# A change to a kernel

A Trainium2 kernel in raw Bass. Each change is traced through the code before it is run; then its result is given, and at the end why.

## The inputs

From the reference program:

~~~python
D_MODEL = 1024
BATCH = 1
SEQ = 2048
DEPTH = 2
DEC_BATCH = 8
DEC_SEQ = 1
PAST_LEN = 16384
PAGE_SIZE = 128
N_EVEN = (DEPTH + 1) // 2
N_ODD = DEPTH // 2
RMS_EPS = 1e-6
NORM_EPS = 1e-5
RET_HEADS = 4
RET_DK = D_MODEL // RET_HEADS // 2
RET_DV = D_MODEL // RET_HEADS
RET_QK_WIDTH = RET_HEADS * RET_DK
RET_V_WIDTH = RET_HEADS * RET_DV
RET_CHUNK = 128
ROPE_BASE = 10000.0
S5_GROUP = 16
S5_WIDTH = D_MODEL
S5_GROUPS = S5_WIDTH // S5_GROUP
S5_STATE = 64
S5_DT_MIN = 1e-3
S5_DT_MAX = 1e-1
HG_HEAD_DIM = 128
HG_WIDTH = D_MODEL
HG_HEADS = HG_WIDTH // HG_HEAD_DIM
HG_CHUNK = 64
MIX0_WIDTH = RET_V_WIDTH + S5_WIDTH
IN0_WIDTH = 2 * RET_QK_WIDTH + 2 * RET_V_WIDTH + 2 * S5_WIDTH
SPLIT0 = (RET_QK_WIDTH, 2 * RET_QK_WIDTH, 2 * RET_QK_WIDTH + RET_V_WIDTH,
          2 * RET_QK_WIDTH + 2 * RET_V_WIDTH, 2 * RET_QK_WIDTH + 2 * RET_V_WIDTH + S5_WIDTH)
IN1_WIDTH = 4 * HG_WIDTH
kernel_name = "retnet_s5_hgrn2_hybrid_step"
~~~

The reference program's inputs, by name, type and shape:

~~~text
x_prompt: float32 [1, 2048, 1024]
x_sample: float32 [8, 1, 1024]
state_ret: float32 [1, 8, 4, 128, 256]
state_s5_re: float32 [1, 8, 64, 64]
state_s5_im: float32 [1, 8, 64, 64]
state_hgrn: float32 [1, 8, 8, 128, 128]
norm_w: float32 [2, 1024]
final_norm_w: float32 [1024]
w_in0: float32 [1, 1024, 5120]
ret_gn_w: float32 [1, 1024]
s5_lam_re: float32 [1, 64, 64]
s5_lam_im: float32 [1, 64, 64]
s5_log_dt: float32 [1, 64]
s5_b_re: float32 [1, 64, 64, 16]
s5_b_im: float32 [1, 64, 64, 16]
s5_c_re: float32 [1, 64, 16, 64]
s5_c_im: float32 [1, 64, 16, 64]
s5_d: float32 [1, 1024]
s5_glu_w: float32 [1, 1024, 1024]
s5_glu_b: float32 [1, 1024]
w_out0: float32 [1, 2048, 1024]
w_in1: float32 [1, 1024, 4096]
hg_lower_bounds: float32 [2, 1024]
hg_norm_w: float32 [1, 1024]
w_out1: float32 [1, 1024, 1024]
~~~

## The kernel

This version passes the check below. Parts that the changes do not touch are left out, as marked.

~~~python
from contextlib import ExitStack, contextmanager
import concourse.bass as bass
from concourse import mybir
F32 = mybir.dt.float32
F32R = mybir.dt.float32r
ACT = mybir.ActivationFunctionType
ALU = mybir.AluOpType
P = 128
D = 1024
KD = D // P
T = 2048
NT = T // P
NS = 8
# ... lines 14 to 16 left out
CREDIT = 16
# ... lines 18 to 20 left out
NPAIR = NG // 2
GC = 16
NP = 64
HALF = T // 2
NTH = NT // 2
CHH = HALF // L8
UCH = NS + 1 + CHH + 1 + NS
YCH = UCH - NS - 1
XC = CHH + 1
# ... lines 30 to 37 stand in the diff
    shape = list(ap.shape)
    shape[axis] = n
    return ap.broadcast_to(shape)
def pipelined(eng, front, back, count=NT):
    front(0, 0, 0)
    with eng.Fori(0, count // 2 - 1) as i:
        front(i * 2 + 1, i, 1)
        back(i * 2, i, 0)
        front(i * 2 + 2, i + 1, 0)
        back(i * 2 + 1, i, 1)
    front(count - 1, count // 2 - 1, 1)
    back(count - 2, count // 2 - 1, 0)
@contextmanager
def semaphores(nc, tag):
    made = []
    def sem(name):
        made.append(nc.alloc_semaphore(name=f"{tag}_{name}"))
        return made[-1]
# ... lines 56 to 66 stand in the diff
    else:
        with eng.Fori(0, n) as i:
            body(i)
def project_s5(nc, a, x_in, z, y_dram, out_p, out_s):
# ... lines 71 to 73 left out
    IN = NS + 1 + CHH
    STEPS = 17
    EV, BLKS = 4, 6
    with ExitStack() as ctx:
        def sb(name, shape, dt=F32):
# ... lines 79 to 86 left out
        w_raw = [sb(f"w_raw{i}", [P, KD, P]) for i in range(2)]
        w_hi = [sb(f"w_hi{i}", [P, KD, P], F32R) for i in range(2)]
        w_lo = [sb(f"w_lo{i}", [P, KD, P], F32R) for i in range(2)]
        xt = [sb(f"xt{i}", [P, D]) for i in range(2)]
        xn = [sb(f"xn{i}", [P, D]) for i in range(2)]
# ... lines 92 to 97 left out
        room = shared[:]
# ... lines 99 to 125 left out
        mag8, cos8, sin8 = (sb(n, [P, NPAIR]) for n in ("mag8", "cos8", "sin8"))
        turn_re, turn_im = sb("turn_re", [P, NPAIR, XC]), sb("turn_im", [P, NPAIR, XC])
# ... lines 128 to 136 left out
        gs = [in_x(UP, 2, P) for _ in range(2)]
        u = [in_x(2 * UP, UCH) for _ in range(2)]
        h_stack = in_x(UP, 2, YCH)
        y = [[in_x(2, YCH) for _ in range(UP)] for _ in range(2)]
        m_re, m_im, h_in, h_turned = (in_x(UP, 2, XC) for _ in range(4))
        ps = ctx.enter_context(nc.psum_tensor("p0_psum", [P, 8, BLK], F32))
        const_ld, s5_ld = sem("const_ld"), sem("s5_ld")
        x_ld, w_ld = [sem(f"x_ld{i}") for i in range(4)], [sem(f"w_ld{i}") for i in range(2)]
# ... lines 145 to 151 stand in the diff
         ev_done, zeroed, waited) = (sem(n) for n in (
             "sq_done", "rms_done", "rstd_done", "eps_set", "xn_done", "tp_done", "hi_done", "lo_done", "w_hi_done",
             "w_lo_done", "blk_done", "ev_done", "zeroed", "waited"))
        slot_ld = [sem(f"slot_ld{i}") for i in range(2)]
        wt_st, k_st, g_st = ([sem(f"{n}_st{i}") for i in range(2)] for n in ("wt", "k", "g"))
        y_st = [sem(f"y_st{i}") for i in range(2)]
        zero_st, kmat_st, out_st = sem("zero_st"), sem("kmat_st"), sem("out_st")
        (chain, dt_done, mag_done, red_done, sin_done, setup_done, prod_done, wg_done, w_done, wt_mm, wt_done,
         k_mm, k_done, g_done, x_mm, step_done, hs_done, y_mm, y_done) = (
             sem(n) for n in ("chain", "dt_done", "mag_done", "red_done", "sin_done", "setup_done", "prod_done",
                              "wg_done", "w_done", "wt_mm", "wt_done", "k_mm", "k_done", "g_done", "x_mm",
                              "step_done", "hs_done", "y_mm", "y_done"))
        def tiles_of(hf):
            return [(t, NTH * hf + t, P) for t in range(NTH)] + ([(NTH, NT, NS)] if hf == 0 else [])
# ... lines 166 to 181 left out
        def stores_before(hf, s):
            return CREDIT + sum(store_units(h, k) for h in range(2) for k in range(s % 2, N_P0, 2) if (h, k) < (hf, s))
        block = ctx.enter_context(nc.Block())
        @block.sync
# ... lines 186 to 193 stand in the diff
                    sp.wait_ge(xn_done, no - 3)
                sp.dma_start(x_of(no)[0:n, :], x_in["x"][tile, :, :] if n == P else x_in["s"])\
                    .then_inc(x_ld[slot_of(no)], 16)
            load_x(0, *tiles_of(0)[0])
            sp.dma_start(wrow[:], a["norm_w"][0].unsqueeze(0).broadcast_to([P, D])).then_inc(const_ld, 16)
            load_x(0, *tiles_of(0)[1])
            sp.dma_start(ident[:], a["ident"]).then_inc(const_ld, 16)
            for t in tiles_of(0)[2:4]:
                load_x(0, *t)
            for par in range(2):
                sp.dma_start(w_raw[par][:], a["w_in0"][par]).then_inc(w_ld[par], 16)
            for t in tiles_of(0)[4:7]:
                load_x(0, *t)
# ... lines 207 to 209 left out
            for c in range(2):
                for q in range(2):
                    sp.dma_start(s_stack[c * NP:(c + 1) * NP, :, q, :], a["s5_s0"][q * NP:(q + 1) * NP, c, :, :])\
# ... lines 213 to 218 stand in the diff
            def load_unit(half, n, i, par):
                def at(n, per):
                    return slice(n * per, (n + 1) * per) if isinstance(n, int) else bass.ds(n * per, per)
# ... lines 222 to 229 left out
            def strips(hf, s0, n, job):
                def two(i):
                    for par in range(2):
                        s = i * 2 + (s0 + par)
                        sp.wait_ge(w_lo_done, i * 2 + (hf * N_P0 + s0 + par + 1))
                        if not (isinstance(i, int) and s0 + 2 * i + 2 == N_P0):
                            sp.dma_start(w_raw[par][:], a["w_in0"][i * 2 + (s0 + par + 2)]).then_inc(w_ld[par], 16)
                        elif hf == 0:
                            sp.dma_start(w_raw[par][:], a["w_in0"][par]).then_inc(w_ld[par], 16)
# ... lines 239 to 243 left out
                        if job == "setup":
                            for e in range(2):
                                j = i * 4 + (2 * (s0 - SETUP_0) + 2 * par + e)
                                sp.wait_ge(k_done, i * 4 + (2 * (s0 - SETUP_0) + 2 * par + e + 3))
                                sp.dma_start(kpad[bass.ds(i * 8 + 2 * (2 * (s0 - SETUP_0) + 2 * par + e), 2), :, P:2 * P]
                                             .rearrange("g ch x -> (g ch) x"), kt[e][:]).then_inc(k_st[e], 16)
                                sp.wait_ge(g_done, i * 4 + (2 * (s0 - SETUP_0) + 2 * par + e + 1))
                                sp.dma_start(g_dram[j], g_stack[e].rearrange("p q t o -> p q (t o)"))\
                                    .then_inc(g_st[e], 16)
# ... lines 253 to 263 left out
            def kmats():
                sp.wait_ge(zero_st, 16)
                for e in range(2):
                    sp.wait_ge(k_st[e], 16 * (NPAIR // 2) + CREDIT)
                    sp.wait_ge(g_st[e], 16 * (NPAIR // 2) + CREDIT)
                    sp.wait_ge(wt_st[e], 16 * (NPAIR // 2) + CREDIT)
                for r in range(L8):
# ... lines 271 to 281 stand in the diff
                    sp.wait_ge(k_done, NPAIR + 2)
                    sp.wait_ge(kmat_st, 16 * L8)
                strips(0, s0, n, job)
            sp.wait_ge(hs_done, NU + 1)
            sp.dma_start(out_s, s_new[:]).then_inc(out_st, 16)
            for t in tiles_of(1)[EARLY:]:
                load_x(1, *t)
            for s0, n, job in STRETCHES[1]:
                if job == "unit":
                    sp.wait_ge(xn_done, 2 * NTH + 1)
# ... lines 292 to 297 left out
            for par in range(2):
                sp.wait_ge(y_st[par], 64 * NU + CREDIT)
        @block.gpsimd
        def _(pool):
            for hf in range(2):
                with pool.Fori(0, N_P0 // 2) as i:
                    for par in range(2):
                        pool.wait_ge(w_ld[par], i * 16 + (16 * (N_P0 // 2) * hf + 16))
                        pool.wait_ge(blk_done, i * (6 - 2 * hf) + (blocks_before(hf, par) - (3, 2)[hf]))
                        pool.sem_inc(waited, 1)
                        pool.tensor_copy(w_hi[par][:], w_raw[par][:]).then_inc(w_hi_done, 1)
                        pool.wait_ge(w_hi_done, i * 2 + (N_P0 * hf + par + 1))
                        pool.tensor_tensor(w_lo[par][:], w_raw[par][:], w_hi[par][:].bitcast(F32),
                                           ALU.subtract).then_inc(w_lo_done, 1)
        @block.scalar
        def _(act):
            for par in range(2):
                act.sem_inc(stored[par], CREDIT)
                act.sem_inc(wt_st[par], CREDIT)
                act.sem_inc(y_st[par], CREDIT)
# ... lines 318 to 320 left out
            def square(hf, t, tile, n):
                no, par = no_of(hf, t), no_of(hf, t) % 2
                act.wait_ge(x_ld[slot_of(no)], 16 * loads_of(no))
                if hf == 0 and no >= 2:
                    act.wait_ge(tp_done, no - 1)
                if hf:
                    act.wait_ge(rstd_done, no - 1)
                junk = xn[par] if hf == 0 else unused
                act.activation(junk[0:n, :], x_of(no)[0:n, :], ACT.Square, scale=D ** -0.5,
                               accum_out=stat[par][0:n, 0:1]).then_inc(sq_done, 1)
                act.wait_ge(sq_done, no + 1)
                act.activation(stat[par][0:n, 1:2], stat[par][0:n, 0:1], ACT.Sqrt, bias=eps[0:n, :])\
                    .then_inc(rms_done, 1)
            def high(hf, t, tile, n):
                no, par = no_of(hf, t), no_of(hf, t) % 2
                act.wait_ge(tp_done, no + 1)
                if hf:
                    act.wait_ge(blk_done, blocks_before(0, N_P0 - 1) + (t * P + n - 1) // 344 + 1)
                act.activation(h_hi[:, :, t * P:t * P + n], tp_view(par, n), ACT.Copy).then_inc(hi_done, 1)
# ... lines 340 to 350 stand in the diff
                for front, back in zip(tiles[1:], tiles):
                    square(hf, *front)
                    high(hf, *back)
                high(hf, *tiles[-1])
            def evict(hf, s0, i, par):
                act.wait_ge(stored[par], i * store_units(hf, s0) + stores_before(hf, s0 + par))
                for b, (c0, n) in enumerate(HBLOCKS[hf]):
                    act.wait_ge(blk_done, i * (6 - 2 * hf) + (blocks_before(hf, s0 + par) + b + 1))
                    bank = ps[:, b if hf == 0 else 2 * par + b, :]
                    if s0 >= N_U:
                        act.activation(out_flat[par][:, c0:c0 + n], bank[:, 0:n], ACT.Copy).then_inc(ev_done, 1)
                        continue
                    n = min(HALF, c0 + n) - c0
                    o = out_buf[par][:, ::-1, NS + 1 + c0 // L8:NS + 1 + (c0 + n) // L8]
                    ins = act.activation(o.rearrange("p l c -> p c l"),
                                         bank[:, 0:n].rearrange("p (c l) -> p c l", l=L8), ACT.Copy)
                    if hf == 0 and b == 2:
                        act.activation(out_buf[par][:, 0, 0:NS], bank[:, n:n + NS], ACT.Copy)
                        ins = act.activation(out_buf[par][:, L8 - 1, UCH - NS:UCH], bank[:, n:n + NS], ACT.Copy)
                    ins.then_inc(ev_done, 1)
                if s0 < N_U:
                    return
                act.wait_ge(ev_done, i * (6 - 2 * hf) + (blocks_before(hf, s0 + par + 1) - BLKS + EV))
                k = bass.ds(i * 2 + (s0 + par - N_U), 1) if not isinstance(i, int) else \
                    slice(i * 2 + s0 + par - N_U, i * 2 + s0 + par - N_U + 1)
                act.dma_start(z["z"][hf * NTH:(hf + 1) * NTH, :, k, :].rearrange("t p s c -> p t (s c)"),
                              out_flat[par][:, 0:HALF].rearrange("p (t c) -> p t c", c=P)).then_inc(stored[par], 16)
                if hf == 0:
                    act.dma_start(z["zs"][:, k, :].rearrange("p s c -> p (s c)"), out_flat[par][:, HALF:COLS[0]])\
                        .then_inc(stored[par], 16)
            def strips(hf, s0, n, job):
                def two(i):
                    for par in range(2):
                        evict(hf, s0, i, par)
                        if job == "setup":
                            for e in range(2):
                                at = 2 * (s0 - SETUP_0) + 2 * par + e
                                act.wait_ge(wt_mm, i * 4 + (at + 1))
                                act.wait_ge(wt_st[e], i * 32 + (16 * (at // 2) + CREDIT))
# ... lines 390 to 392 left out
                                act.dma_start(wt_dram[i * 4 + at], wt[e]).then_inc(wt_st[e], 16)
                        if job == "unit":
                            act.wait_ge(y_mm, i * 2 + (NU * hf + par + 3))
                            act.wait_ge(y_st[par], i * 64 + (64 * (NU // 2) * hf + CREDIT))
# ... lines 397 to 409 left out
                                     .rearrange("o t c -> t o c"), y[par][jj][:, c, :]).then_inc(y_st[par], 16)
            act.wait_ge(eps_set, 1)
# ... lines 412 to 428 stand in the diff
                strips(1, s0, n, job)
            for par in range(2):
                act.wait_ge(stored[par], stores_before(1, N_P0 - 2 + par) + 16)
        @block.vector
        def _(dve):
            def normalise(hf, t, tile, n):
                no, par = no_of(hf, t), no_of(hf, t) % 2
                dve.wait_ge(rms_done, no + 1)
                dve.reciprocal(stat[par][0:n, 2:3], stat[par][0:n, 1:2]).then_inc(rstd_done, 1)
                dve.wait_ge(rstd_done, no + 1)
                dve.scalar_tensor_tensor(out=normed(no)[0:n, :], in0=x_of(no)[0:n, :],
                                         scalar=stat[par][0:n, 2:3], in1=wrow[0:n, :],
                                         op0=ALU.mult, op1=ALU.mult).then_inc(xn_done, 1)
            def low(hf, t, tile, n):
                no, par = no_of(hf, t), no_of(hf, t) % 2
                dve.wait_ge(hi_done, no + 1)
                cols = slice(t * P, t * P + n)
                dve.tensor_tensor(h_lo[:, :, cols], tp_view(par, n), h_hi[:, :, cols].bitcast(F32),
                                  ALU.subtract).then_inc(lo_done, 1)
# ... lines 448 to 458 stand in the diff
                for front, back in zip(tiles[1:], tiles):
                    normalise(hf, *front)
                    low(hf, *back)
                low(hf, *tiles[-1])
            dve.memset(eps[:], RMS_EPS).then_inc(eps_set, 1)
            for par in range(2):
                dve.memset(out_flat[par], 0.0)
                dve.memset(w_apart[par][:], 0.0)
                dve.sem_inc(k_st[par], CREDIT)
                dve.sem_inc(g_st[par], CREDIT)
            dve.memset(zeros[:], 0.0).then_inc(zeroed, 1)
            dve.sem_inc(k_done, 2)
# ... lines 471 to 473 left out
            def link(ins):
                links[0] += 1
                ins.then_inc(chain, 1)
                dve.wait_ge(chain, links[0])
# ... lines 478 to 493 left out
            dve.tensor_scalar(mabs[:], mabs[:], -1.0, PI / 2, ALU.mult, ALU.add).then_inc(red_done, 1)
# ... lines 495 to 526 left out
            dve.tensor_tensor(d_diag, bcast(d_in[:], 2, GC), bcast(diag[:], 1, NPAIR), ALU.mult)\
                .then_inc(setup_done, 1)
            dve.wait_ge(setup_done, 1)
            dve.tensor_copy(cos8[:], cos[:])
            dve.tensor_copy(sin8[:], sin[:])
            link(dve.tensor_copy(mag8[:], mag[:]))
            for _ in range(3):
                dve.tensor_tensor(t0[:], cos8[:], cos8[:], ALU.mult)
                dve.tensor_tensor(t1[:], sin8[:], sin8[:], ALU.mult)
                dve.tensor_tensor(turns[:], cos8[:], sin8[:], ALU.mult)
                link(dve.tensor_tensor(red[:], mag8[:], mag8[:], ALU.mult))
# ... lines 538 to 566 stand in the diff
            link(ins)
            for c in range(2):
# ... lines 569 to 574 stand in the diff
                    bcast(base[:, :, bass.ds(j, 1), :].rearrange("p c j h -> p c (j h)"), 2, L8),
                    bcast(bcast(power[:, bass.ds(j, 1), c, first:first + L8].rearrange("p j k -> p (j k)"), 1, 2), 3,
                          GC), ALU.mult)
# ... lines 578 to 585 left out
            def tables(j, i, par):
                dve.wait_ge(k_mm, j + 1)
                if not isinstance(j, int) or j:
                    dve.wait_ge(g_done, j)
# ... lines 590 to 599 left out
                dve.wait_ge(g_st[par], i * 16 + CREDIT)
                dve.wait_ge(prod_done, j * 3 + 3)
                for q in range(2):
                    rows = slice(q * NP, (q + 1) * NP)
                    dve.tensor_tensor(g_stack[par][0:NP, q], prod[0][rows, 0], prod[1][rows, 1], ALU.add)
                    ins = dve.tensor_tensor(g_stack[par][NP:P, q], prod[0][rows, 1], prod[1][rows, 0], ALU.subtract)
                ins.then_inc(g_done, 1)
            def take_k(j, i, par):
                dve.wait_ge(k_mm, j + 3)
                dve.wait_ge(k_st[par], i * 16 + CREDIT)
                dve.tensor_copy(kt[par][:, GC:P], ps[0:2 * GC, 6 + par, GC:P])
                dve.tensor_tensor(kt[par][:, 0:GC], ps[0:2 * GC, 6 + par, 0:GC],
                                  d_diag[:, bass.ds(j, 1), :].rearrange("p j o -> p (j o)"),
# ... lines 613 to 620 stand in the diff
                got = ps[:, 4:4 + UP, 0:2 * IN].rearrange("p j (c n) -> p j c n", c=2)
                re, im = bcast(turn_re[:, pairs, :], 2, 2), bcast(turn_im[:, pairs, :], 2, 2)
                done = [0]
# ... lines 624 to 652 left out
                for q in range(2):
# ... lines 654 to 656 left out
                    step(dve.tensor_tensor(h_stack[NP:P, :, q, 0:XC], m_re[rows, :, 1, :], m_im[rows, :, 0, :],
                                           ALU.add))
                step(dve.tensor_tensor(h_last[:, 0, pairs], m_re[:, :, 0, CHH], m_im[:, :, 1, CHH], ALU.subtract))
                step(dve.tensor_tensor(h_last[:, 1, pairs], m_re[:, :, 1, CHH], m_im[:, :, 0, CHH], ALU.add))
                assert done[0] == STEPS, done
                dve.tensor_copy(h_stack[:, :, :, XC:YCH], s_stack[:, pairs, :, :]).then_inc(hs_done, 1)
            def units(half):
# ... lines 664 to 673 stand in the diff
            units(0)
            prelude(1)
            units(1)
        @block.tensor
        def _(pe):
# ... lines 679 to 682 left out
            def turn_tiles(hf, first, last):
                for t, _, n in tiles_of(hf)[first:last]:
                    no, par = no_of(hf, t), no_of(hf, t) % 2
                    pe.wait_ge(xn_done, no + 1)
# ... lines 687 to 691 left out
                    ins.then_inc(tp_done, 1)
            def prelude(hf):
                if hf:
                    pe.wait_ge(y_done, NU + 1)
                turn_tiles(hf, 0, TURNED[hf][0])
            def strip(hf, s0, i, par):
                pe.wait_ge(w_lo_done, i * 2 + (N_P0 * hf + s0 + par + 1))
                for b, (c0, n) in enumerate(HBLOCKS[hf]):
                    if s0 == 0 and par == 0:
                        if b:
                            turn_tiles(hf, TURNED[hf][b - 1], TURNED[hf][b])
                        pe.wait_ge(lo_done, min(no_of(hf, (c0 + n + P - 1) // P), no_of(hf, len(tiles_of(hf)))))
# ... lines 704 to 732 left out
            def strips(hf, s0, n, job):
                def two(i):
                    for par in range(2):
# ... lines 736 to 740 left out
                        if job == "setup":
                            for e in range(2):
# ... lines 743 to 749 left out
                                pe.wait_ge(k_done, i * 4 + (at + 1))
# ... lines 751 to 758 left out
            for s0, n, job in STRETCHES[0]:
                if job == "unit":
                    pe.wait_ge(wt_done, NPAIR + 2)
                    pe.wait_ge(k_done, NPAIR + 2)
# ... lines 763 to 766 left out
def combine(nc, tag, mix, n_k, w_out, x_in, x_out, norm_w):
    with ExitStack() as ctx:
        def sb(name, shape, dt=F32):
# ... lines 770 to 784 left out
        wrow, xn = staging[0], staging[1:3]
        w_ld, m_ld = [sem(f"w_ld{i}") for i in range(len(slots))], [sem(f"m_ld{i}") for i in range(2)]
# ... lines 787 to 790 left out
        def tiles(eng, body, first=0):
# ... lines 792 to 797 left out
        def _(sp):
            for k in range(n_k):
                if k >= len(slots):
                    sp.wait_ge(w_lo_done, k - len(slots) + 1)
                sp.dma_start(slots[k % len(slots)], w_out[k * P:(k + 1) * P, :]).then_inc(w_ld[k % len(slots)], 16)
# ... lines 803 to 805 left out
            sp.dma_start(wrow[:], norm_w.unsqueeze(0).broadcast_to([P, D])).then_inc(const_ld, 16)
# ... lines 807 to 816 left out
        def _(pool):
            pool.sem_inc(m_lo_done, 2)
            def tile(t, i, par, n):
                pool.wait_ge(m_hi_done, t + 1)
                pool.tensor_tensor(m_lo[par][:, :, 0:n], m_raw[par][:, :, 0:n],
                                   m_hi[par][:, :, 0:n].bitcast(F32), ALU.subtract).then_inc(m_lo_done, 1)
            tiles(pool, tile)
        @block.tensor
        def _(pe):
# ... lines 826 to 849 left out
        def _(dve):
            dve.memset(eps[:], RMS_EPS).then_inc(eps_set, 1)
            for k in range(n_k):
                dve.wait_ge(w_hi_done, k + 1)
                dve.tensor_tensor(wo_lo[:, k, :], slots[k % len(slots)],
                                  wo_hi[:, k, :].bitcast(F32), ALU.subtract).then_inc(w_lo_done, 1)
            dve.sem_inc(sum_done, 2)
            dve.wait_ge(const_ld, 16)
            def tile(t, i, par, n):
                dve.wait_ge(mm_done, t + 3)
                dve.wait_ge(x_ld[par], i * 16 + 16)
                dve.wait_ge(stored[par], i * 16 + CREDIT)
                dve.tensor_tensor(xo[par][0:n, :], psum[0:n, par, :, :].rearrange("p h c -> p (h c)"),
                                  xi[par][0:n, :], ALU.add).then_inc(sum_done, 1)
# ... lines 864 to 871 left out
        def _(act):
            for par in range(2):
                act.sem_inc(stored[par], CREDIT)
                act.sem_inc(xn_st[par], CREDIT)
            for k in range(n_k):
                act.wait_ge(w_ld[k % len(slots)], 16 * (k // len(slots) + 1))
# ... lines 878 to 883 left out
            def high(t, i, par, n=P):
                act.wait_ge(m_ld[par], i * 16 + 16)
                act.wait_ge(mm_done, t + 1)
                act.activation(m_hi[par][:, :, 0:n], m_raw[par][:, :, 0:n], ACT.Copy).then_inc(m_hi_done, 1)
            def finish(t, i, par, n=P):
# ... lines 889 to 891 left out
                act.wait_ge(xn_st[par], i * 16 + CREDIT)
# ... lines 893 to 899 left out
                act.dma_start(dst, xn[par][0:n, :]).then_inc(xn_st[par], 16)
# ... lines 901 to 913 left out
            for done in (stored, xn_st):
                act.wait_ge(done[0], 16 * (NT // 2 + 1) + CREDIT)
                act.wait_ge(done[1], 16 * (NT // 2) + CREDIT)
def retention_glu(nc, a, z, y_dram, mix, out_p, out_s):
    gammas = [1.0 - 2.0 ** (-5.0 - h) for h in range(RH)]
    with ExitStack() as ctx:
        def sb(name, shape, dt=F32):
            return ctx.enter_context(nc.sbuf_tensor(f"rg_{name}", shape, dt))
        def two(name, shape, dt=F32):
# ... lines 923 to 935 left out
        w_raw, w_hi, w_lo = sb("w_raw", [P, 2, KD, P]), two("w_hi", [P, KD, P], F32R), two("w_lo", [P, KD, P], F32R)
# ... lines 937 to 949 left out
        ld, stored, w_ld, z_ld, g_stored = ([sem(f"{n}{i}") for i in range(2)] for n in (
# ... lines 951 to 986 left out
        def _(sp):
# ... lines 988 to 1004 left out
            def load_strip(g):
                if g >= 2:
                    sp.wait_ge(w_lo_done, g - 1)
                sp.dma_start(w_raw[:, g % 2], a["glu_w"][g % KD]).then_inc(w_ld[g % 2], 16)
            def load_gate(g):
# ... lines 1010 to 1012 left out
                sp.dma_start(zg[:, g % 2, 0:HALF].rearrange("p (t c) -> p t c", c=P),
                             z["z"][hf * NTH:(hf + 1) * NTH, :, s, :].rearrange("t p c -> p t c")).then_inc(z_ld[g % 2], 16)
# ... lines 1015 to 1080 left out
        def _(pool):
# ... lines 1082 to 1107 left out
            def split(g):
                par = g % 2
                pool.wait_ge(w_ld[par], 16 * (g // 2 + 1))
                if g >= 2:
                    pool.wait_ge(blk_done, block_no(g - 1, 0))
                pool.tensor_copy(w_hi[par][:], w_raw[:, par]).then_inc(w_hi_done, 1)
                pool.wait_ge(w_hi_done, g + 1)
                pool.tensor_tensor(w_lo[par][:], w_raw[:, par], w_hi[par][:].bitcast(F32), ALU.subtract)\
                    .then_inc(w_lo_done, 1)
# ... lines 1117 to 1133 left out
        def _(act):
# ... lines 1135 to 1156 left out
            def high(hf, r):
                act.wait_ge(y_ld[r % 4], 16 * ((KD * hf + r) // 4 + 1))
                for c0, c1, l, s in row_views(hf, r):
                    ins = act.activation(h_hi[:, r, c0:c1].rearrange("p (c t) -> p c t", t=l), s, ACT.Copy)
                    ins.then_inc(y_hi_done, 1)
# ... lines 1162 to 1202 left out
        def _(dve):
# ... lines 1204 to 1237 left out
            def low(hf, r):
                views = row_views(hf, r)
                dve.wait_ge(y_hi_done, 2 * min(KD * hf + r + 1, KD) + max(0, KD * hf + r + 1 - KD))
                for c0, c1, l, s in views:
                    ins = dve.tensor_tensor(h_lo[:, r, c0:c1].rearrange("p (c t) -> p c t", t=l), s,
                                            h_hi[:, r, c0:c1].bitcast(F32).rearrange("p (c t) -> p c t", t=l),
                                            ALU.subtract)
                ins.then_inc(y_lo_done, 1)
# ... lines 1246 to 1328 left out
            dve.tensor_scalar(k_nat[0][0:NS, :, :], ps_k[0:NS], float(P) ** -0.5, None, ALU.mult).then_inc(k_done, 1)
            dve.wait_ge(k_done, NT + 1)
# ... lines 1331 to 1342 left out
            for h in range(RH):
                dve.wait_ge(s_ld[h], 16)
                for c in range(NS // 2):
                    dve.wait_ge(kv_mm, h * (NS // 2) + c + 1)
                    s = s_state[h][:, 2 * c:2 * c + 2, :]
                    dve.scalar_tensor_tensor(out=s, in0=s, scalar=gammas[h],
                                             in1=ps_s[:, 2 * (c % 2):2 * (c % 2) + 2, :],
                                             op0=ALU.mult, op1=ALU.add).then_inc(kv_done, 1)
# ... lines 1351 to 1360 left out
        def _(pe):
# ... lines 1362 to 1373 left out
            def scores(t):
                pe.wait_ge(k_done, t + 1)
# ... lines 1376 to 1489 left out
def project_hgrn(nc, a, x_in, z, mix, out_p, out_s, x_out):
    SUB = 32
# ... lines 1492 to 1498 left out
    with ExitStack() as ctx:
        def sb(name, shape, dt=F32):
            return ctx.enter_context(nc.sbuf_tensor(f"p1_{name}", shape, dt))
        def two(name, shape, dt=F32):
# ... lines 1503 to 1505 left out
        w_raw, w_hi, w_lo = two("w_raw", [P, KD, P]), two("w_hi", [P, KD, P], F32R), two("w_lo", [P, KD, P], F32R)
        xt, xn, stat = two("xt", [P, D]), two("xn", [P, D]), two("stat", [P, 3])
# ... lines 1508 to 1511 left out
        e_b, top, tot, rtot, low, one_less, less_one = (sb("e_b", [P, 2, KD]), sb("top", [P, KD]), sb("tot", [P, KD]),
# ... lines 1513 to 1517 left out
        i_nat, k_nat, score, o_nat, square, log_f = (sb(n, [P, H4, P]) for n in (
# ... lines 1519 to 1538 left out
        w_ld, stored = ([sem(f"{n}{i}") for i in range(2)] for n in ("w_ld", "stored"))
# ... lines 1540 to 1568 left out
        def tiles_of(hf):
            return [(t, NTH * hf + t, P) for t in range(NTH)] + ([(NTH, NT, NS)] if hf == 0 else [])
# ... lines 1571 to 1602 left out
        def _(sp):
            def load_x(hf, t, tile, n):
                no = no_of(hf, t)
                if no >= 4:
                    sp.wait_ge(tp_done, no - 3)
                sp.dma_start(x_slot[no % 4][0:n, :], x_in["xn"][tile, :, :] if n == P else x_in["xns"])\
                    .then_inc(x_ld[no % 4], 16)
# ... lines 1610 to 1630 left out
            def strip(g):
                if g + 2 < N_STRIPS:
                    sp.wait_ge(w_lo_done, g + 1)
                    sp.dma_start(w_raw[g % 2][:], a["w_in1"][(g + 2) % N_P1]).then_inc(w_ld[g % 2], 16)
# ... lines 1635 to 1644 stand in the diff
                load_x(0, *t)
            for g in range(BEGIN):
# ... lines 1647 to 1680 left out
            for k in range(OUT + N_OUT):
# ... lines 1682 to 1687 left out
                for e in range(2):
# ... lines 1689 to 1696 left out
                    if e == 1:
                        if k == BEFORE_B + 1:
                            sp.dma_start(raw_d[:], z["zs"]).then_inc(d_ld, 16)
                            sp.wait_ge(tp_done, N_A + NTH)
# ... lines 1701 to 1706 left out
                        if k == OWN_END + 1:
# ... lines 1708 to 1711 left out
                            sp.dma_start(wrow[:], a["final_norm_w"].unsqueeze(0).broadcast_to([P, D])).then_inc(final_ld, 16)
# ... lines 1713 to 1740 left out
        def _(pool):
            def split(g):
                par = g % 2
                pool.wait_ge(w_ld[par], 16 * (g // 2 + 1))
                if g >= 2:
                    pool.wait_ge(blk_done, blocks_to(g - 1))
                pool.tensor_copy(w_hi[par][:], w_raw[par][:]).then_inc(w_hi_done, 1)
                pool.wait_ge(w_hi_done, g + 1)
                pool.tensor_tensor(w_lo[par][:], w_raw[par][:], w_hi[par][:].bitcast(F32), ALU.subtract)\
                    .then_inc(w_lo_done, 1)
# ... lines 1751 to 1771 left out
            def own_gates():
# ... lines 1773 to 1779 left out
                pool.tensor_tensor(own_f, own_f, rows(low), ALU.add).then_inc(f_done, 1)
# ... lines 1781 to 1783 left out
            def split_mixed(c):
# ... lines 1785 to 1790 left out
                pool.tensor_tensor(m_lo[c % 2][:, :, 0:n], m_raw[c % 2][:, :, 0:n], m_hi[c % 2][:, :, 0:n].bitcast(F32),
                                   ALU.subtract).then_inc(m_lo_done, 1)
            def weights(rows):
# ... lines 1794 to 1801 stand in the diff
                for e in range(2):
                    if slot(k, e) is not None and slot(k, e) + 1 < N_STRIPS:
                        split(slot(k, e) + 1)
# ... lines 1805 to 1817 left out
        def _(act):
            def high(hf, t, tile, n):
                no, par = no_of(hf, t), no_of(hf, t) % 2
                act.wait_ge(tp_done, no + 1)
                if hf:
                    act.wait_ge(blk_done, blocks_to(N_P1 - 1) + (t * P + n - 1) // 344 + 1)
                act.activation(h_hi[:, :, t * P:t * P + n], tp_view(hf, par, n), ACT.Copy).then_inc(hi_done, 1)
            def prelude(hf):
                for t in tiles_of(hf):
                    high(hf, *t)
# ... lines 1828 to 1854 left out
            def turned_keys(n):
                act.wait_ge(kt_mm, n + 1)
                act.activation(k_nat[:], ps_s, ACT.Copy).then_inc(k_done, 1)
# ... lines 1858 to 1866 left out
            def exps(n):
# ... lines 1868 to 1873 left out
                for j in range(NSUB):
                    k = k_ref[par][:, j, :, 0:SUB * (j + 1)]
# ... lines 1876 to 1884 stand in the diff
                act.wait_ge(o_copied, HH)
                for h in range(HH):
                    ins = act.activation(square[0:NS, h % H4, :], o_all[:, h, :], ACT.Square, scale=P ** -0.5,
# ... lines 1888 to 1923 left out
        def _(dve):
            def lower(hf, t, tile, n):
# ... lines 1926 to 1928 left out
                dve.tensor_tensor(h_lo[:, :, cols], tp_view(hf, par, n), h_hi[:, :, cols].bitcast(F32),
                                  ALU.subtract).then_inc(lo_done, 1)
            def prelude(hf):
                for t in tiles_of(hf):
                    lower(hf, *t)
            def evict(g, blocks):
                if g is None:
                    return
                hf, par = half_of(g), g % 2
                for b, (c0, n) in enumerate(HBLOCKS[hf]):
                    if b not in blocks:
                        continue
                    if b == 0 and g >= 2:
                        dve.wait_ge(stored[par], store_count(g))
                    dve.wait_ge(blk_done, blocks_to(g) + b + 1)
                    dve.tensor_copy(out_buf[par][:, c0:c0 + n], ps[:, b, 0:n])\
                        .then_inc(ev_done, 1)
            links = [0]
            def link(ins):
                links[0] += 1
                ins.then_inc(chain, 1)
                dve.wait_ge(chain, links[0])
# ... lines 1951 to 1963 left out
            def relative(n):
# ... lines 1965 to 1972 left out
                split = c[:].rearrange("p h (j s) -> p (h j) s", s=SUB)
                dve.tensor_tensor(q_ref[par][:].rearrange("p h (j s) -> p (h j) s", s=SUB), split,
                                  bcast(split[:, :, MID], 2, SUB), ALU.subtract).then_inc(rel_done, 1)
                for j in range(NSUB):
                    m = SUB * (j + 1)
                    dve.tensor_tensor(k_ref[par][:, j, :, 0:m], bcast(c[:, :, SUB * j + MID], 2, m),
                                      c[:, :, 0:m], ALU.subtract).then_inc(rel_done, 1)
# ... lines 1980 to 2007 left out
            def queries(n):
                par = n % 2
# ... lines 2010 to 2019 stand in the diff
            link(dve.tensor_tensor(e_b[:], e_b[:], bcast(rtot[:], 1, 2), ALU.mult))
            link(dve.tensor_tensor(low[:], e_b[:, 0], e_b[:, 1], ALU.add))
            link(dve.tensor_tensor(low[:], low[:], e_b[:, 0], ALU.subtract))
            link(dve.tensor_scalar(less_one[:], low[:], -1.0, None, ALU.add))
            dve.tensor_scalar(one_less[:], low[:], -1.0, 1.0, ALU.mult, ALU.add).then_inc(low_done, 1)
# ... lines 2025 to 2048 left out
            def add_own(h, c):
# ... lines 2050 to 2052 left out
                dve.tensor_tensor(s, s, ps_kv, ALU.add).then_inc(kv_done, 1)
# ... lines 2054 to 2065 left out
            def add_out(c):
# ... lines 2067 to 2071 left out
                dve.tensor_tensor(xo[par][0:n, :], ps[0:n, 2 * par:2 * par + 2, :].rearrange("p h c -> p (h c)"),
                                  xi[par][0:n, :], ALU.add).then_inc(sum_done, 1)
# ... lines 2074 to 2090 left out
            for k in range(OUT + N_OUT + 1):
# ... lines 2092 to 2127 left out
                evict(slot(k, 1), (2,))
                if k == LAST_STRIP:
                    weights(range(4, KD))
                if out_tile(k - 1) is not None:
                    norm_out(k - 1 - OUT)
# ... lines 2133 to 2142 stand in the diff
                        pe.wait_ge(lo_done, no - 1)
                    for k in range(KD):
                        ins = pe.transpose(tp_view(hf, par, n)[:, k, :], x_slot[no % 4][0:n, k * P:(k + 1) * P],
                                           ident[0:n, 0:n])
                    ins.then_inc(tp_done, 1)
            def strip(g):
                if g is None:
                    return
                hf, s, par = half_of(g), g % N_P1, g % 2
                pe.wait_ge(w_lo_done, g + 1)
                for b, (c0, n) in enumerate(HBLOCKS[hf]):
# ... lines 2154 to 2159 stand in the diff
                        pe.wait_ge(ev_done, before)
                    bank = ps[:, b, 0:n]
# ... lines 2162 to 2190 left out
            def outputs(n):
                par = n % 2
                pe.wait_ge(k_done, n + 1)
# ... lines 2194 to 2217 left out
            def turn_own(h):
                if h == 0:
                    pe.wait_ge(dk_done, 1)
                    pe.wait_ge(lo_done, N_A + NTH)
# ... lines 2222 to 2248 left out
            def out_part(c, half):
# ... lines 2250 to 2259 left out
                for k in range(KD):
                    for j, (m, w) in enumerate(((m_hi, wo_hi), (m_hi, wo_lo), (m_lo, wo_hi))):
                        ins = pe.matmul(ps[0:n, 2 * par + half, :], m[par][:, k, 0:n],
                                        w[:, k, half * BLK:(half + 1) * BLK],
# ... lines 2264 to 2275 stand in the diff
                if 0 <= k - 1 < N_HG:
                    turn_k(k - 1)
# ... lines 2278 to 2299 left out
        return nc.dram_tensor(name, shape, F32, kind="Internal").ap()
# ... lines 2301 to 2333 left out
        "w_in1": by_group(strips(f("w_in1")[0])), "hg_bounds": f("hg_lower_bounds").reshape(2, KD, P).transpose(2, 0, 1),
# ... lines 2335 to 2386 left out
~~~

## The check

Each version is built for the chip and then run in the instruction-level simulator with its race detector on. The run must end, and the outputs must be finite and agree with the reference within bounds. A version can fail by a data race, a semaphore race, a deadlock, NaN or inf, wrong values, a read of memory that it has not written, or a refusal by the build. The simulator fills memory that was never written with NaN and refuses most reads of bytes that still belong to an earlier tile. The race detector takes semaphore waits and drains, with what follows from them, as order. Queue order serves between TensorE's matmuls and transposes, except in the row-tile case below; on another engine it does not order a compute instruction's write after an earlier compute instruction's read, whatever the distance. It also counts as data races, when nothing orders them, two engines on one PSUM bank and 32-partition quadrant, reads included; two matmuls from different row tiles of one tiling mode into one bank and quadrant; and two Pool instructions in which different Q7 cores both read or both write the same 16 partitions, the cores being counted from each operand's start partition. A wait on an engine's compute instruction covers its earlier compute instructions. Most reads of SBUF or PSUM bytes last written under another tensor's name are refused, padding included.

## Change 1, to the kernel above

~~~diff
--- before.py
+++ after.py
@@ -30,8 +30,7 @@
 COLS = (HALF + NS, HALF)
 HBLOCKS = (((0, 344), (344, 344), (688, 344)), ((0, 512), (512, 512)))
 N_U, N_P0 = KD, 40
-STRETCHES = (((0, 2, None), (2, 2, None), (4, 2, None), (6, 2, "setup"), (8, 14, "setup"), (22, 2, None),
-              (24, 16, "unit")),
+STRETCHES = (((0, 2, None), (2, 2, None), (4, 4, "setup"), (8, 12, "setup"), (20, 4, None), (24, 16, "unit")),
              ((0, 2, None), (2, 6, None), (8, 2, None), (10, 16, "unit"), (26, 12, None), (38, 2, None)))
 def bcast(ap, axis, n):
     ap = ap.unsqueeze(axis)
@@ -56,11 +55,10 @@
     yield sem
     nc.clear_and_free_semaphores(made)
     nc.all_engine_barrier()
-SETUP_0 = 6
-NORM_B = 22
+SETUP_0 = 4
 UP = 2
 NU = NPAIR // UP
-TURNED = ((5, 7, 9), (6, 8))
+TURNED = ((5, 7, 9), (4, 8))
 def rounds(eng, n, body):
     if n == 1:
         body(0)
@@ -145,7 +143,8 @@
         a_slots = [xt[0][:], xt[1][:], turn_re[:].rearrange("p j c -> p (j c)")[:, 0:D],
                    turn_im[:].rearrange("p j c -> p (j c)")[:, 0:D]]
         b_slots = [xt[0][:], xt[1][:], xn[0][:], xn[1][:]]
-        unused = room[:, 2 * D:3 * D]
+        spare, bt_room = [room[:, 4256 + i * D:4256 + (i + 1) * D] for i in range(4)], room[:, 2 * D:3 * D]
+        unused = room[:, 6400:6400 + D]
         EARLY = 4
         stored = [sem(f"stored{i}") for i in range(2)]
         (sq_done, rms_done, rstd_done, eps_set, xn_done, tp_done, hi_done, lo_done, w_hi_done, w_lo_done, blk_done,
@@ -186,8 +185,10 @@
         def _(sp):
             def load_x(hf, t, tile, n):
                 no = no_of(hf, t)
-                if hf and t < EARLY:
-                    sp.wait_ge(setup_done, 2)
+                if hf and t < 2:
+                    sp.wait_ge(xn_done, (NTH + 1, NTH - 2)[t])
+                elif hf and t < EARLY:
+                    sp.wait_ge(tp_done, (NTH + 1, NTH)[t - 2])
                 elif hf:
                     sp.wait_ge(tp_done, no - EARLY + 1)
                 elif no >= 4:
@@ -213,6 +214,8 @@
                         .then_inc(s5_ld, 16)
             for t in tiles_of(0)[7:]:
                 load_x(0, *t)
+            for t in tiles_of(1)[:EARLY]:
+                load_x(1, *t)
             sp.wait_ge(zeroed, 1)
             sp.dma_start(kpad[:, :, 0:P].rearrange("(j g) ch x -> (g ch) j x", g=2), bcast(zeros[:], 1, NPAIR))\
                 .then_inc(zero_st, 16)
@@ -271,11 +274,7 @@
                     sp.dma_start(kmat[:, r * GC:(r + 1) * GC, :], kpad[:, :, (r + 1) * GC:(r + 1) * GC + P])\
                         .then_inc(kmat_st, 16)
             for s0, n, job in STRETCHES[0]:
-                if s0 == NORM_B:
-                    for t in tiles_of(1)[:EARLY]:
-                        load_x(1, *t)
                 if job == "unit":
-                    sp.wait_ge(xn_done, NTH + 1 + EARLY)
                     kmats()
                     for par in range(2):
                         sp.wait_ge(stored[par], stores_before(0, N_U + par))
@@ -340,11 +339,11 @@
             def prelude(hf):
                 tiles = tiles_of(hf)
                 if hf:
-                    high(hf, *tiles[0])
-                    for front, back in zip(tiles[EARLY:], tiles[1:]):
-                        square(hf, *front)
-                        high(hf, *back)
-                    for t in tiles[NTH + 1 - EARLY:]:
+                    for t in tiles[:EARLY]:
+                        high(hf, *t)
+                    for t in tiles[EARLY:]:
+                        square(hf, *t)
+                    for t in tiles[EARLY:]:
                         high(hf, *t)
                     return
                 square(hf, *tiles[0])
@@ -412,17 +411,17 @@
             prelude(0)
             act.wait_ge(s5_ld, 16 * N_S5)
             act.activation(dt_[:], log_dt[:], ACT.Exp).then_inc(dt_done, 1)
+            act.wait_ge(zeroed, 1)
+            evict(0, 0, 0, 0)
             act.wait_ge(chain, 1)
             act.activation(mag[:], t0[:], ACT.Exp).then_inc(mag_done, 1)
             act.wait_ge(red_done, 2)
             act.activation(sin[:], red[:], ACT.Sin)
             act.activation(cos[:], mabs[:], ACT.Sin).then_inc(sin_done, 1)
-            act.wait_ge(zeroed, 1)
-            for s0, n, job in STRETCHES[0]:
-                if s0 == NORM_B:
-                    act.wait_ge(setup_done, 2)
-                    for t in tiles_of(1)[:EARLY]:
-                        square(1, *t)
+            for t in tiles_of(1)[:EARLY]:
+                square(1, *t)
+            evict(0, 0, 0, 1)
+            for s0, n, job in STRETCHES[0][1:]:
                 strips(0, s0, n, job)
             prelude(1)
             for s0, n, job in STRETCHES[1]:
@@ -448,11 +447,11 @@
             def prelude(hf):
                 tiles = tiles_of(hf)
                 if hf:
-                    low(hf, *tiles[0])
-                    for front, back in zip(tiles[EARLY:], tiles[1:]):
-                        normalise(hf, *front)
-                        low(hf, *back)
-                    for t in tiles[NTH + 1 - EARLY:]:
+                    for t in tiles[:EARLY]:
+                        low(hf, *t)
+                    for t in tiles[EARLY:]:
+                        normalise(hf, *t)
+                    for t in tiles[EARLY:]:
                         low(hf, *t)
                     return
                 normalise(hf, *tiles[0])
@@ -538,29 +537,7 @@
                 dve.tensor_tensor(cos8[:], t0[:], t1[:], ALU.subtract)
                 dve.tensor_scalar(sin8[:], turns[:], 2.0, None, ALU.mult)
                 link(dve.tensor_copy(mag8[:], red[:]))
-            dve.memset(turn_re[:, :, 0], 1.0)
-            dve.memset(turn_im[:, :, 0], 0.0)
-            dve.tensor_copy(turn_re[:, :, 1], cos8[:])
-            link(dve.tensor_copy(turn_im[:, :, 1], sin8[:]))
-            def further(k, jl, jn):
-                shape = [P, jn, k]
-                ta, tb, tc, td = (o[:, 0:jn * k].rearrange("p (j k) -> p j k", k=k) for o in (xt[0], xt[1], xn[0], xn[1]))
-                js, near, far = slice(jl, jl + jn), slice(1, k + 1), slice(k + 1, 2 * k + 1)
-                at_re = turn_re[:, js, k:k + 1].broadcast_to(shape)
-                at_im = turn_im[:, js, k:k + 1].broadcast_to(shape)
-                dve.tensor_tensor(ta, turn_re[:, js, near], at_re, ALU.mult)
-                dve.tensor_tensor(tb, turn_im[:, js, near], at_im, ALU.mult)
-                dve.tensor_tensor(tc, turn_re[:, js, near], at_im, ALU.mult)
-                link(dve.tensor_tensor(td, turn_im[:, js, near], at_re, ALU.mult))
-                dve.tensor_tensor(turn_re[:, js, far], ta, tb, ALU.subtract)
-                link(dve.tensor_tensor(turn_im[:, js, far], tc, td, ALU.add))
-            k = 1
-            while k < CHH:
-                for part in range(max(1, k * NPAIR // D)):
-                    jn = min(NPAIR, D // k)
-                    further(k, part * jn, jn)
-                k *= 2
-            s_tmp = xt[0][:, 0:2 * NPAIR * NS].rearrange("p (c j n) -> p c j n", c=2, n=NS)
+            s_tmp = bt_room[:, 0:2 * NPAIR * NS].rearrange("p (c j n) -> p c j n", c=2, n=NS)
             for c in range(2):
                 dve.tensor_tensor(s_new[:, c], s_old[:, c], bcast(l_same[:, c, :], 2, NS), ALU.mult)
                 ins = dve.tensor_tensor(s_tmp[:, c], s_old[:, 1 - c], bcast(l_swap[:, c, :], 2, NS), ALU.mult)
@@ -569,6 +546,8 @@
                 ins = dve.tensor_tensor(s_new[:, c], s_new[:, c], s_tmp[:, c], ALU.add)
             ins.then_inc(setup_done, 1)
             dve.wait_ge(setup_done, 2)
+            for t in tiles_of(1)[:EARLY]:
+                normalise(1, *t)
             def power_products(j, base, first, tmp, c):
                 return dve.tensor_tensor(
                     tmp[c],
@@ -613,8 +592,33 @@
                                   ALU.add).then_inc(k_done, 1)
             pipelined(dve, tables, take_k, NPAIR)
             take_k(NPAIR - 1, NPAIR // 2 - 1, 1)
-            for t in tiles_of(1)[:EARLY]:
-                normalise(1, *t)
+            for e in range(2):
+                dve.wait_ge(wt_st[e], 16 * (NPAIR // 2) + CREDIT)
+                dve.wait_ge(g_st[e], 16 * (NPAIR // 2) + CREDIT)
+            dve.wait_ge(k_done, NPAIR + 2)
+            dve.wait_ge(g_done, NPAIR)
+            dve.memset(turn_re[:, :, 0], 1.0)
+            dve.memset(turn_im[:, :, 0], 0.0)
+            dve.tensor_copy(turn_re[:, :, 1], cos8[:])
+            link(dve.tensor_copy(turn_im[:, :, 1], sin8[:]))
+            def further(k, jl, jn):
+                shape = [P, jn, k]
+                ta, tb, tc, td = (o[:, 0:jn * k].rearrange("p (j k) -> p j k", k=k) for o in spare)
+                js, near, far = slice(jl, jl + jn), slice(1, k + 1), slice(k + 1, 2 * k + 1)
+                at_re = turn_re[:, js, k:k + 1].broadcast_to(shape)
+                at_im = turn_im[:, js, k:k + 1].broadcast_to(shape)
+                dve.tensor_tensor(ta, turn_re[:, js, near], at_re, ALU.mult)
+                dve.tensor_tensor(tb, turn_im[:, js, near], at_im, ALU.mult)
+                dve.tensor_tensor(tc, turn_re[:, js, near], at_im, ALU.mult)
+                link(dve.tensor_tensor(td, turn_im[:, js, near], at_re, ALU.mult))
+                dve.tensor_tensor(turn_re[:, js, far], ta, tb, ALU.subtract)
+                link(dve.tensor_tensor(turn_im[:, js, far], tc, td, ALU.add))
+            k = 1
+            while k < CHH:
+                for part in range(max(1, k * NPAIR // D)):
+                    jn = min(NPAIR, D // k)
+                    further(k, part * jn, jn)
+                k *= 2
             def unit(half, i, par):
                 base, pairs = i * (2 * STEPS) + (NU * half + par) * STEPS + 1, bass.ds(i * (2 * UP) + UP * par, UP)
                 at = i * 2 + (NU * half + par)
@@ -664,10 +668,6 @@
                 with dve.Fori(0, NU // 2) as i:
                     for par in range(2):
                         unit(half, i, par)
-            for e in range(2):
-                dve.wait_ge(wt_st[e], 16 * (NPAIR // 2) + CREDIT)
-                dve.wait_ge(g_st[e], 16 * (NPAIR // 2) + CREDIT)
-            dve.wait_ge(k_done, NPAIR + 2)
             link(dve.memset(h_in[:, :, :, 0], 0.0))
             dve.sem_inc(step_done, 1)
             dve.sem_inc(hs_done, 1)
@@ -1635,10 +1635,12 @@
                 if g:
                     store_strip(g - 1)
             sp.dma_start(ident[:], a["ident"]).then_inc(ident_ld, 16)
-            for t in tiles_of(0)[:4]:
+            for t in tiles_of(0)[:2]:
                 load_x(0, *t)
-            for par in range(2):
-                sp.dma_start(w_raw[par][:], a["w_in1"][par]).then_inc(w_ld[par], 16)
+            sp.dma_start(w_raw[0][:], a["w_in1"][0]).then_inc(w_ld[0], 16)
+            for t in tiles_of(0)[2:4]:
+                load_x(0, *t)
+            sp.dma_start(w_raw[1][:], a["w_in1"][1]).then_inc(w_ld[1], 16)
             for d, s in ((causal, "causal"), (eye8, "eye8"), (bounds, "hg_bounds"), (head_w, "hg_norm_w")):
                 sp.dma_start(d[:], a[s]).then_inc(const_ld, 16)
             for t in tiles_of(0)[4:]:
@@ -1794,8 +1796,8 @@
                 for r in rows:
                     pool.wait_ge(wo_ld[wo_slot(r)], 16)
                     pool.tensor_copy(wo_hi[:, r, :], wo_raw[r]).then_inc(wo_hi_done, 1)
+            split(0)
             pool.wait_ge(const_ld, 16 * N_CONST)
-            split(0)
             for g in range(BEGIN):
                 split(g + 1)
             for k in range(OUT + N_OUT):
@@ -1876,9 +1878,9 @@
                     act.wait_ge(rel_done, n * PIECES + (j + 3))
                     act.activation(k, k, ACT.Exp).then_inc(expk_done, 1)
             act.wait_ge(eps_set, 1)
+            prelude(0)
             act.wait_ge(chain, 2)
             act.activation(e_b[:], bounds[:], ACT.Exp).then_inc(eb_done, 1)
-            prelude(0)
             act.wait_ge(low_done, 1)
             log_gates(0)
             def square_own():
@@ -2010,10 +2012,10 @@
                 dve.wait_ge(expq_done, n + 1)
                 dve.tensor_tensor(q_ref[par][:], q_ref[par][:], raw[par][:, 0:H4, :], ALU.mult).then_inc(qref_done, 1)
             dve.memset(eps[:], RMS_EPS).then_inc(eps_set, 1)
+            prelude(0)
             dve.wait_ge(const_ld, 16 * N_CONST)
             link(dve.tensor_tensor(top[:], bounds[:, 0], bounds[:, 1], ALU.max))
             link(dve.tensor_tensor(bounds[:], bounds[:], bcast(top[:], 1, 2), ALU.subtract))
-            prelude(0)
             dve.wait_ge(eb_done, 1)
             link(dve.tensor_tensor(tot[:], e_b[:, 0], e_b[:, 1], ALU.add))
             link(dve.reciprocal(rtot[:], tot[:]))
@@ -2133,10 +2135,10 @@
         @block.tensor
         def _(pe):
             pe.wait_ge(ident_ld, 16)
-            def prelude(hf):
+            def prelude(hf, first, last):
                 if hf:
                     pe.wait_ge(ev_done, blocks_to(N_P1))
-                for t, _, n in tiles_of(hf):
+                for t, _, n in tiles_of(hf)[first:last]:
                     no, par = no_of(hf, t), no_of(hf, t) % 2
                     pe.wait_ge(x_ld[no % 4], 16 * (no // 4 + 1))
                     if t >= 2:
@@ -2154,6 +2156,8 @@
                     if s == 0 and hf:
                         pe.wait_ge(lo_done, N_A + NTH)
                     elif s == 0:
+                        if b:
+                            prelude(0, TURNED[0][b - 1], TURNED[0][b])
                         pe.wait_ge(lo_done, min(no_of(hf, (c0 + n + P - 1) // P), no_of(hf, len(tiles_of(hf)))))
                     before = blocks_to(g - 1) + b + 1 if g else 0
                     if before:
@@ -2264,12 +2268,12 @@
                                         start=(k == 0 and j == 0), stop=(k == KD - 1 and j == 2))
                 if half:
                     ins.then_inc(mm_done, 1)
-            prelude(0)
+            prelude(0, 0, TURNED[0][0])
             for g in range(BEGIN):
                 strip(g)
             for k in range(OUT + N_OUT):
                 if k == BEFORE_B:
-                    prelude(1)
+                    prelude(1, 0, NTH)
                 strip(slot(k, 0))
                 if out_tile(k) is not None:
                     out_part(k - OUT, 0)
~~~

### Trace

1. Hunks, in order.
- STRETCHES[0]: setup strips move from 6..21 to 4..19. SETUP_0 becomes 4, NORM_B goes, TURNED[1] becomes (4, 8).
- Buffers: `spare` = room[4256:8352], four slices of 1024; `bt_room` = room[2048:3072]; `unused` = room[6400:7424].
- SP `load_x` for half 1: new waits on xn_done and tp_done. Its first four calls move ahead of the kpad zero store, and the SP wait `xn_done, NTH + 1 + EARLY` goes.
- ACT and DVE `prelude(1)`: four highs/lows, four squares/normalises, four highs/lows.
- ACT: strip 0 evicted before mag, early squares after Sin, then strip 1.
- DVE: `s_tmp` moves from xt[0] to bt_room, normalise(1, 0..3) moves ahead of the tables, and the turn tables move behind take_k with temporaries in spare.
- project_hgrn: x and w loads interleaved; `split(0)` before const_ld; ACT and DVE `prelude(0)` moved earlier; PE transposes 5, 6 and 7, 8 placed inside strip 0.

2. Setup counts. NG = 64 gives NPAIR = 32. Strips 4..7 give pair indices 2*(s0-4)+2*par+e = 0..3 at i=0 and 4..7 at i=1. The stretch at 8 starts at index 8, and with i=5 it ends at 20+8+3 = 31. Thus 32 pairs are covered once. The stretch (4,4) ends at strip 7, so `s0 >= N_U` does not change inside it. Total strips: 2+2+4+12+4+16 = 40.

3. Is a u-strip inside a Fori new? Half 1 already has (2, 6, None), with `i` a loop value and strips below 8. ACT `evict` waits `i * store_units(hf, s0)` and `i * 6`, both linear in the stretch. The SP store lines are left out.

4. Do the early x loads overwrite live hf0 tiles? a_slots and b_slots share xt[0], xt[1]. Half-0 tiles 0, 4, 8 use slot 0 and 1, 5 use slot 1. The waits 9 and 6 mean tiles 8 and 5 are normalised, which fits b slots 0 and 1 for t=0 and 1. Slots xn[0] and xn[1] hold normalised tiles 8 and 7; tp_done 9 and 8 mean PE has read them. Squares of these tiles precede through rms_done. This assumes `x_of` counts half-1 slots from t, whose lines are left out; the wait values agree with that. The load into each x_ld slot follows a met wait on its earlier count, so the semaphore is unambiguous.

5. Can SP deadlock at `tp_done, 9`? Tiles 7 and 8 are turned inside PE strip 0, before its third block. PE needs w_lo_done 1, whose w_raw[0] was requested earlier, and lo_done from the hf0 preludes. The s5 loads are also before this wait. No cycle.

6. ACT order. `evict(0,0,0,0)` needs zeroed (now waited first) and PE's three blocks. Squares no=9, 10 need rstd_done 8, 9, met by half 0. Square no=11 needs 10, which is DVE normalise(1, 0), after setup_done 2. DVE needs dt_done, mag_done and sin_done, all issued by ACT before the squares. Square no=12 needs 11, one normalise later. PE may stall on strip 1's eviction, but no printed DVE setup wait ahead of these normalises needs strip 1. The ACT loop starts at STRETCHES[0][1:], so strips 0 and 1 are not evicted twice.

7. stat reuse: square writes column 0 and Sqrt writes column 1; the previous reader of column 1 is the reciprocal covered by rstd_done no-1. Column 2 belongs to DVE. Closed.

8. Does `unused` meet DVE temporaries? Before the tables, DVE waits rms_done up to 13, so all four early junk writes have landed before tables or `further` touch 6400..7424. s_tmp takes 2*32*8 = 512 elements at 2048..2559, apart from `unused`. Whether other setup data occupies either region is in lines left out. Previously, junk writes at 2048..3071 came at strip 22, after all wt_mm, so that history does not show that the region is dead at setup_done 1. The question stays open.

9. Spare. Each temporary is at most jn*k = 1024 elements (k=32: 32*32; k=64: two parts of 16*64). Before the first write DVE waits wt_st, g_st, k_done 34 and g_done 32, so wt and g stores, the last product reads and take_k are over. Inside `further`, link after td orders the products before the sums, and link after turn_im covers the earlier turn_re instruction too. The next call's writes to ta..td therefore follow their reads. The Vector page of the Trainium skill says DRAIN does not make a read-after-write safe; these waits do.

10. Does the removed SP xn_done wait expose gs or u loads to spare? The listed unit buffers add to gs 1024, u 1168, h_stack 548, y 1096, then m_re, m_im, h_in, h_turned 4*516 = 2064. 4256+2064 = 6320, just below 6400, which suggests spare begins at m_re, leaving gs and u below it; the base offset is in lines left out. m_re..h_turned are DVE work, and the h_in memset follows the final link. SP still waits all k_st, g_st and wt_st, so table stores are finished. The wait's other role, ordering the early junk writes before the unit loads, is now held by normalise before the tables.

11. turn_re and turn_im are a slots 2 and 3, whose last hf0 tiles 6 and 7 are normalised long before. cos8 and sin8 are separate tensors. The first unit reads turns only after the last link.

12. Half-1 prelude. PE turns tiles 0..3, and block 0 (columns 0..511) waits lo_done no_of(1,4) = 13, which the four lows supply. It then turns 4..7. ACT squares no=13..16 need rstd 12..15; DVE normalises 4..7 after its four lows. SP loads t=4 after tp_done 10. No transpose of tiles 4..7 is required before block 0, so no cycle. Junk then falls at 6400, above `y`, so outstanding y stores are not touched.

13. project_hgrn. PE turns 0..4, and block 0 of strip 0 waits lo_done 3. SP's load of tile 8 needs tp_done 5, met by the first five. Tiles 5, 6 precede block 1 (lo_done 6), and 7, 8 precede block 2 (lo_done 9). w_lo_done 1 needs only split(0), with no const_ld. For the bank question: the earlier code let block 0 start after lo_done 7 at most, with both parities of tp_view possibly still being read by ACT or DVE, and passed the detector. Half-0 tp_view therefore lies outside bank 0; `lower` needs only its own tile. Blocks 1 and 2 were likewise allowed at lo_done 6 and 9; bank 1 could meet tiles 7 and 8 reads, so bank 1 is outside too. In bank 2, tile 5..8 turns precede block 2, whose lo_done 9 closes all reads.

14. hgrn ACT/DVE: both run prelude(0) before the chain. ACT's chain wait 2 follows DVE's links, and DVE's eb_done follows ACT's Exp. Both sides moved together. Pool waits const_ld before any use other than split(0), and split(0) has w_ld[0]. No cycle.

15. Weighing. All printed counts and orders close. The riskiest access is `further` writing room[4256:8352] beside SP unit loads, closed for the tables by the k_done, g_done, wt_st and g_st waits, and for gs and u by the size sum. What remains is whether hidden setup lines use xt, xn, 2048..2559 or 6400..7423 at the earlier time. No printed line shows such a use, and the deliberate split between s_tmp and `unused` fits the lifetimes. The forecast is a pass, with clobbered setup data as the main alternative.

Verdict before the run: it passes the check (chance of passing: 77 in 100).

### Result

The version passed the check. It also gave the right result on a Trainium2 chip.

## Why change 1 passed

A near version failed with a data race:

~~~text
RaceCondition: Single-core race (core 0)
WRITE(p0_shared) without proper synchronization with prior op READ(p0_shared) which is DVE instruction #769, but this WRITE is only synchronized with DVE instructions through #718. The current op is SDMA packets on HWDGE queue of SP (qSPDynamicHW) engines 0,1,2,3,4,5,6,7,8,9,10,11,12,13,14,15 (#188 on engine 0).
Prior Instruction I-2383 : DVE TensorTensor wait:S[p0_chain]>=71 out=[dt.float32@p0_turn_re_set+2129:[[4128, 128], [129, 16], [1, 64]]] in=[dt.float32@p0_shared_set:[[9600, 128], [1, 1024]], dt.float32@p0_shared_set+1024:[[9600, 128], [1, 1024]]] op=AluOpType.subtract 
[cut]
~~~

From that version to this one:

~~~diff
--- before.py
+++ after.py
@@ -144,5 +144,5 @@
                    turn_im[:].rearrange("p j c -> p (j c)")[:, 0:D]]
         b_slots = [xt[0][:], xt[1][:], xn[0][:], xn[1][:]]
-        spare, bt_room = [room[:, i * D:(i + 1) * D] for i in range(4)], room[:, 2 * D:3 * D]
+        spare, bt_room = [room[:, 4256 + i * D:4256 + (i + 1) * D] for i in range(4)], room[:, 2 * D:3 * D]
         unused = room[:, 6400:6400 + D]
         EARLY = 4
@@ -593,4 +593,7 @@
             pipelined(dve, tables, take_k, NPAIR)
             take_k(NPAIR - 1, NPAIR // 2 - 1, 1)
+            for e in range(2):
+                dve.wait_ge(wt_st[e], 16 * (NPAIR // 2) + CREDIT)
+                dve.wait_ge(g_st[e], 16 * (NPAIR // 2) + CREDIT)
             dve.wait_ge(k_done, NPAIR + 2)
             dve.wait_ge(g_done, NPAIR)
@@ -666,8 +669,4 @@
                     for par in range(2):
                         unit(half, i, par)
-            for e in range(2):
-                dve.wait_ge(wt_st[e], 16 * (NPAIR // 2) + CREDIT)
-                dve.wait_ge(g_st[e], 16 * (NPAIR // 2) + CREDIT)
-            dve.wait_ge(k_done, NPAIR + 2)
             link(dve.memset(h_in[:, :, :, 0], 0.0))
             dve.sem_inc(step_done, 1)
~~~

The tightest place is the turn-table build. It now runs after `take_k`, with its temporaries in `room`, while SP may already be filling unit buffers there. SP's `kmats()` waits cover `k_st`, `g_st` and `wt_st`, so they reach only the DVE work behind those stores. No printed SP wait ahead of the first unit loads covers `further`.

The near version had `room[:, i * D:(i + 1) * D]`. Its message shows I-2383 subtracting elements 0..1023 and 1024..2047 of p0_shared into `turn_re` at 2129 = 16*129+65, the second k=64 part. An SP DMA write there was synchronised only through DVE #718, before the read as #769. It is likely a `wk` or `km` load.

This version puts `spare` at 4256..8351. The listed buffers before `m_re` total 3836 elements, and `wk` and `km` ahead of them 2048, so `gs` and `u` end at 4240, below `spare`. The waits on `wt_st` and `g_st`, moved ahead of `further`, likely keep table stores still reading the new region safe; 4256 without them was not run.

In the kernel before the change, `further` used `xt` and `xn`, and the SP loads into them waited `setup_done, 2`. The deciding rule is the check's: a DMA's write needs an order, from semaphore waits or drains and what follows from them, after a compute instruction's earlier read of the same bytes. The message applies it.

The trace in hindsight. The forecast was right. Steps 9 and 10 decided it: the waits before `further`, and the size sum that puts `gs` and `u` below `spare`. Recounted: 1024+1168+548+1096 = 3836, plus 2064 = 5900; setup indices 0..31; `lo_done` 13 for half-1 block 0.

Step 10's reading that `spare` begins at `m_re` was a guess and does not hold: with `wk` and `km` ahead of the listed buffers, `m_re` begins at 5884. Steps 4, 8 and 13 also lean on left-out `x_of`, setup lines and `tp_view`. The pass settles in the simulator that 2048..2559 and 6400..7423 were free when written, and that the hgrn banks do not collide; the chip run gave the right result.

To carry over. When temporaries move into a shared buffer and their code moves past a phase change, list every DMA that writes that buffer and find which DVE instruction its waits actually reach. Where they stop short of the new reads, the address ranges must be disjoint, or a further wait ahead of the DMA must reach those reads.
